# A change to a kernel

A Trainium2 kernel in Tile. Each change is traced through the code before it is run; then its result is given, and at the end why.

## The inputs

From the reference program:

~~~python
D_MODEL = 2048
BATCH = 1
SEQ = 256
DEPTH = 2
N_A_LAYERS = (DEPTH + 1) // 2
N_B_LAYERS = DEPTH - N_A_LAYERS
RET_HEADS = 8
RET_DK = D_MODEL // RET_HEADS
RET_DV = 2 * RET_DK
RET_VDIM = RET_HEADS * RET_DV
RET_CHUNK = 128
ROPE_BASE = 10000.0
GN_EPS = 1e-5
ATT_HEADS = 16
ATT_DH = D_MODEL // ATT_HEADS
MOBA_BLOCK = 256
MOBA_TOPK = 3
MOBA_QCHUNK = 16
REL_BUCKETS = 32
REL_MAX_DIST = 1024
D_FF = 4 * D_MODEL
PLE_DIM = 256
RMS_EPS = 1e-6
NEG_INF = -1e30
kernel_name = "yoco_retention_moba_hybrid"
_drawn_inputs = setup_inputs
def setup_inputs(seed: int = 0) -> dict:
    key = jax.random.key(seed)
    ks = jax.random.split(key, 20)
    f32 = jnp.float32
    def normal(k, shape, fan_in):
        return jax.random.normal(k, shape, f32) * (fan_in ** -0.5)
    def gain(k, shape):
        return 1.0 + 0.02 * jax.random.normal(k, shape, f32)
    ret_cols = 2 * D_MODEL + 2 * RET_VDIM
    return {
        "x": jax.random.normal(ks[0], (BATCH, SEQ, D_MODEL), f32),
        "p": jax.random.normal(ks[1], (DEPTH, BATCH, SEQ, PLE_DIM), f32),
        "ret_norm_g": gain(ks[2], (N_A_LAYERS, D_MODEL)),
        "ret_w_in": normal(ks[3], (N_A_LAYERS, D_MODEL, ret_cols), D_MODEL),
        "ret_w_out": normal(ks[4], (N_A_LAYERS, RET_VDIM, D_MODEL), RET_VDIM),
        "kv_norm_g": gain(ks[5], (D_MODEL,)),
        "w_kv": normal(ks[6], (D_MODEL, 2 * D_MODEL), D_MODEL),
        "att_norm_g": gain(ks[7], (N_B_LAYERS, D_MODEL)),
        "att_w_q": normal(ks[8], (N_B_LAYERS, D_MODEL, D_MODEL), D_MODEL),
        "att_w_o": normal(ks[9], (N_B_LAYERS, D_MODEL, D_MODEL), D_MODEL),
        "rel_bias": 0.5 * jax.random.normal(ks[10], (REL_BUCKETS, ATT_HEADS), f32),
        "mlp_norm_g": gain(ks[11], (DEPTH, D_MODEL)),
        "mlp_w_up": normal(ks[12], (DEPTH, D_MODEL, D_FF), D_MODEL),
        "mlp_w_down": normal(ks[13], (DEPTH, D_FF, D_MODEL), D_FF),
        "ple_norm_g": gain(ks[14], (DEPTH, D_MODEL)),
        "ple_w_up": normal(ks[15], (DEPTH, PLE_DIM, D_MODEL), PLE_DIM),
        "ple_w_gate": normal(ks[16], (DEPTH, D_MODEL, D_MODEL), D_MODEL),
        "final_norm_g": gain(ks[17], (D_MODEL,)),
    }
def setup_inputs(seed=0):
    import zlib
    import numpy as np
    out = dict(_drawn_inputs(seed))
    spreads = {}
    factors = {'kv_norm_g': 8.0,
     'att_norm_g': 8.0,
     'mlp_norm_g': 2.77,
     'ple_norm_g': 42.32,
     'final_norm_g': 8.08}
    for name, (base, spread) in spreads.items():
        noise = np.random.default_rng([zlib.crc32(name.encode()), seed]).standard_normal(out[name].shape)
        drawn = base * np.exp(spread * noise) if base else spread * noise
        out[name] = __import__('jax').numpy.asarray(drawn.astype(out[name].dtype))
    for name, factor in factors.items():
        out[name] = (out[name] * factor).astype(out[name].dtype)
    return out
~~~

## The kernel

This version passes the check below. Parts that the changes do not touch are left out, as marked.

~~~python
import math
from itertools import zip_longest
import numpy as np
import concourse.bacc as bacc
import concourse.bass as bass
import concourse.tile as tile
from concourse import mybir
from concourse.bass_utils import run_bass_kernel_spmd
F32 = mybir.dt.float32
F32R = mybir.dt.float32r
I32 = mybir.dt.int32
AF = mybir.ActivationFunctionType
ALU = mybir.AluOpType
AX = mybir.AxisListType
P = 128
S = 256
D = 2048
KD = D // P
DEPTH = 2
RH, RDK, RDV = 8, 256, 512
RV = RH * RDV
AH, DH = 16, 128
GH = 4
FF = 4 * D
FH = FF // 2
PD = 256
RMS_EPS = 1e-6
GN_EPS = 1e-5
NEG = -1e30
UC = 1024
LEAD = 4
LOOK = 4
SOON = 3
HOLD = 4
WARM = 9
FILL = 5
BR = 32
UPLEAD = 6
FAST = (3, 5, 7, 9, 11, 13)
MLP_ORDER = range(16)
RET_FAST = range(10, 16)
RET_ORDER = (0, 1, 2, 10, 3, 11, 4, 12, 5, 13, 6, 14, 7, 15, 8, 9)
RAWS = 3
RING = 3
G_RET, G_MLP0, G_PLE0, G_KV, G_ATT, G_MLP1, G_PLE1, G_FIN = range(8)
def order_a(tiles, per, lead):
    out = [(n, u) for u in range(per) for n in range(lead)]
    return out + [(n, u) for n in range(lead, tiles) for u in range(per)]
def pack(units):
    u = units.reshape(-1, 2, P, UC).transpose(0, 2, 1, 3)
    return u
def cut_a(w, lead):
    k, n = w.shape
    per, tiles = k // UC, n // P
    u = w.reshape(per, 8, P, tiles, P).transpose(3, 0, 2, 1, 4)
    u = u.reshape(tiles, per, P, UC)
    return np.stack([u[a, b] for a, b in order_a(tiles, per, lead)])
def cut_b(w):
    k, n = w.shape
    u = w.reshape(k // 256, 2, P, n // 512, 512).transpose(3, 0, 2, 1, 4)
    return u.reshape(-1, P, UC)
def cut_s(w):
    u = w.reshape(-1, 2, P, 2, 512).transpose(0, 1, 3, 2, 4).reshape(-1, 4, P, 512)[:, [0, 3, 2, 1]]
    return u.reshape(-1, 2, 2, P, 512).transpose(0, 1, 3, 2, 4).reshape(-1, P, UC)
def cut_d(w):
    u = w.reshape(4, 4, P, 2, 2, P).transpose(0, 3, 2, 4, 1, 5)
    return u.reshape(-1, P, UC)
class Core:
    def __init__(self, nc, tc, pools, io):
        self.nc, self.tc, self.io = nc, tc, io
        self.cp, self.wp, self.sp, self.pp = pools
        self.units, self.slots, self.tasks = [], [], {}
        self.pairs, self.prep, self.loaded, self.spent = [], [], 0, 0
    def begin(self, src, pair):
        s = {"first": len(self.units), "pair": len(self.pairs)}
        self.pairs.append({"src": src, "pair": pair})
        self.slots.append(s)
        return s
    def unit(self, src, j, mm):
        i = len(self.units)
        if j % 2 == 0:
            self.begin(src, j // 2)
        s = self.slots[-1]
        if i > 1:
            self.prep.append((i - (SOON if i < 12 + SOON else LOOK), lambda: self.narrow(s, j % 2)))
        self.units.append(lambda: mm(s["h"][:, j % 2], s["l"][:, j % 2]))
        return i
    def at(self, i, fn):
        self.tasks.setdefault(i, []).append(fn)
    def load(self, p):
        t = p["raw"] = self.wp.tile([P, 2, UC], F32, name="raw", tag="raw", bufs=RAWS)
        self.nc.sync.dma_start(t, self.io[p["src"]][p["pair"]])
    def loads(self):
        while self.loaded < min(len(self.pairs), self.spent + RAWS):
            self.load(self.pairs[self.loaded])
            self.loaded += 1
    def operand(self, s):
        for n in "hl":
            s[n] = self.wp.tile([P, 2, UC], F32R, name=f"w{n}", tag=f"w{n}", bufs=RING)
    def narrow(self, s, u):
        raw = self.pairs[s["pair"]]["raw"]
        if u == 0:
            self.operand(s)
        self.split(s["h"][:, u], s["l"][:, u], raw[:, u])
        self.spent += u
    def wide(self, s, src, n):
        self.operand(s)
        h, l = (s[x].rearrange("p a b -> p (a b)")[:, :n] for x in "hl")
        self.split(h, l, src.rearrange("p a b -> p (a b)")[:, :n])
    def run(self):
        for fn in self.tasks.pop(-1, []):
            fn()
        self.prep.reverse()
        for i, mm in enumerate(self.units):
            self.loads()
            while self.prep and self.prep[-1][0] <= i:
                self.prep.pop()[1]()
                self.loads()
            mm()
            for fn in self.tasks.pop(i, []):
                fn()
        while self.tasks:
            for fn in self.tasks.pop(min(self.tasks)):
                fn()
    def steps(self, i, gen, each=1):
        if not next(gen, True):
            self.at(i + 1, lambda: self.more(i + 1, gen, each))
    def more(self, i, gen, each):
        for _ in range(each):
            if next(gen, True):
                return
        self.at(i + 1, lambda: self.more(i + 1, gen, each))
    def bank(self, name, tag="mm", bufs=4):
        return self.pp.tile([P, 512], F32, name=name, tag=tag, bufs=bufs)
    def aux(self, name):
        return self.bank(name, "aux", 2)
    def slot(self, name, shape=(P, 512), dt=F32):
        return self.sp.tile(list(shape), dt, name=name, tag="s")
    def small(self, name):
        return self.slot(name, (P, S))
    def mm_a(self, ps, wh, wl, rhs, first, last, turned=False):
        mm = self.nc.tensor.matmul
        cut = [slice(k * P, (k + 1) * P) for k in range(8)]
        for low in (True, False) if turned else (False, True):
            for k, c in enumerate(cut):
                end = last and k == 7 and low != turned
                if low:
                    mm(ps[:, S:], wl[:, c], rhs[k][:, :S], start=False, stop=end)
                else:
                    mm(ps, wh[:, c], rhs[k], start=first and k == 0, stop=end)
    def phase_a(self, name, src, base, tiles, per, lead, rhs, evac):
        banks = {}
        for j, (n, u) in enumerate(order_a(tiles, per, lead)):
            def mm(wh, wl, n=n, u=u):
                if u == 0:
                    banks[n] = self.bank(f"{name}{n}", *(("y", 2) if 4 <= n < lead else ()))
                self.mm_a(banks[n], wh, wl, [rhs(u * 8 + k) for k in range(8)], u == 0, u == per - 1, u % 2 == 1)
            i = self.unit(src, base + j, mm)
            if u == per - 1:
                self.at(i, lambda n=n, i=i: self.steps(i, evac(n, banks.pop(n))))
    def phase_d(self, name, src, rhs, evac):
        banks = {}
        for u in range(4):
            for v in range(2):
                def mm(wh, wl, u=u, v=v):
                    m = self.nc.tensor.matmul
                    for n in (2 * v, 2 * v + 1):
                        if u == 0:
                            banks[n] = self.bank(f"{name}{n}")
                        ps = banks[n]
                        for j in range(4):
                            c, x = slice((4 * (n % 2) + j) * P, (4 * (n % 2) + j + 1) * P), rhs(4 * u + j)
                            m(ps, wh[:, c], x, start=u + j == 0, stop=False)
                            m(ps[:, S:], wl[:, c], x[:, :S], start=False, stop=u == 3 and j == 3)
                            if u + v + n == 0 and j == 1:
                                self.idle(FILL)
                i = self.unit(src, 2 * u + v, mm)
                if u == 3:
                    for n in (2 * v, 2 * v + 1):
                        self.at(i, lambda n=n, i=i: self.steps(i, evac(n, banks.pop(n))))
    def mm_b(self, ps, wh, wl, x, t, j, first, last):
        mm = self.nc.tensor.matmul
        c, a, b = slice(j * 512, (j + 1) * 512), slice(t * P, (t + 1) * P), slice(S + t * P, S + (t + 1) * P)
        mm(ps, x[:, a], wh[:, c], start=first, stop=False)
        mm(ps, x[:, a], wl[:, c], start=False, stop=False)
        mm(ps, x[:, b], wh[:, c], start=False, stop=last)
    def phase_b(self, name, src, base, per, rhs, evac):
        banks = []
        for u in range(per):
            def mm(wh, wl, u=u):
                if u == 0:
                    banks.extend(self.bank(f"{name}{t}_") for t in range(2))
                for j in range(2):
                    for t in range(2):
                        self.mm_b(banks[t], wh, wl, rhs(2 * u + j), t, j, u + j == 0, u == per - 1 and j == 1)
            i = self.unit(src, base + u, mm)
        self.at(i, lambda: evac(banks))
        return i
    def project(self, name, src, base, per, rhs, evac):
        for c in range(KD // 4):
            b = len(self.units)
            self.phase_b(f"{name}{c}_", src, base + c * per, per, rhs, lambda banks, c=c, i=b + per - 1: evac(c, banks, i))
    def split(self, dst_h, dst_l, src):
        self.nc.scalar.copy(dst_h, src)
        self.nc.vector.tensor_sub(dst_l, src, dst_h.bitcast(F32))
    def fold(self, dst, ps):
        self.nc.scalar.copy(dst, ps[:, :S])
        self.nc.vector.tensor_add(dst, dst, ps[:, S:])
    def scaled(self, n, g, src):
        t = self.slot(f"x{g}_{n}", dt=F32R)
        gs = self.g[:, g, n:n + 1]
        self.nc.scalar.activation(t[:, :S], src, AF.Copy, scale=gs)
        self.nc.vector.scalar_tensor_tensor(t[:, S:], src, gs, t[:, :S].bitcast(F32), op0=ALU.mult, op1=ALU.subtract)
        return t
    def scaled2(self, n, g, src):
        out = []
        for b in range(2):
            t = self.slot(f"x{g}_{n + b}", dt=F32R)
            out.append((t, src[:, b * S:(b + 1) * S], self.g[:, g, n + b:n + b + 1]))
        for t, x, gs in out:
            self.nc.scalar.activation(t[:, :S], x, AF.Copy, scale=gs)
        for t, x, gs in out:
            self.nc.vector.scalar_tensor_tensor(t[:, S:], x, gs, t[:, :S].bitcast(F32), op0=ALU.mult, op1=ALU.subtract)
        return [t for t, _, _ in out]
    def square(self, c):
        if c == 0:
            self.ssq = self.cp.tile([P, 2, KD // 4], F32, name="ssq", tag="ssq", bufs=2)
        for t in range(2):
            self.nc.scalar.activation(self.slot("sq"), self.h[c][:, t], AF.Square, accum_out=self.ssq[:, t, c:c + 1])
    def turn(self, c, a):
        ps = self.aux("xt")
        for b in range(2):
            for t in range(2):
                o, f = 2 * b + t, 2 * a + b
                self.nc.tensor.transpose(ps[:, o * P:(o + 1) * P], self.h[c][:, t, f * P:(f + 1) * P], self.ident)
        return ps
    def drip(self, c, when, gain):
        self.square(c)
        for a, i in enumerate(when):
            def first(a=a, i=i):
                ps = self.turn(c, a)
                def second():
                    n = 4 * c + 2 * a
                    self.xx[n], self.xx[n + 1] = self.scaled2(n, gain, ps)
                self.at(i + 1, second)
            self.at(i, first)
    def finish(self, c, i, gains):
        self.square(c)
        st = {}
        def turn():
            for a in range(2):
                st[a] = self.turn(c, a)
        def split(f, g, xs):
            n, b = 4 * c + f, f % 2
            xs[n] = self.scaled(n, g, st[f // 2][:, b * S:(b + 1) * S])
# ... lines 256 to 260 left out
    def rsqrt(self, dst, src, eps, n, scale=1.0):
        v = self.nc.vector
        a = self.cp.tile([P, n], F32, name="rs_a", tag="rs_a", bufs=2)
        y = self.cp.tile([P, n], F32, name="rs_y", tag="rs_y", bufs=2)
        w = self.cp.tile([P, n], F32, name="rs_w", tag="rs_w", bufs=2)
        v.tensor_scalar(a, src, scale, eps, op0=ALU.mult, op1=ALU.add)
        v.tensor_single_scalar(y.bitcast(I32), a.bitcast(I32), 1, ALU.logical_shift_right)
        v.tensor_scalar(y.bitcast(I32), y.bitcast(I32), -1, 0x5F3759DF, op0=ALU.mult, op1=ALU.add)
        for c in (3.0, 12.0, 768.0):
            v.tensor_mul(w, y, y)
            v.tensor_mul(w, w, a)
            v.scalar_tensor_tensor(y, w, c, y, op0=ALU.subtract, op1=ALU.mult)
        if dst is None:
            return y
        v.tensor_scalar_mul(dst, y, -1.0 / 8192.0)
    def stats_a(self):
        m = self.cp.tile([P, 2], F32, name="ms", tag="ms", bufs=2)
        self.nc.vector.reduce_sum(m, self.ssq, axis=AX.X)
        self.nc.vector.tensor_scalar_mul(m, m, 1.0 / D)
        self.rn = self.cp.tile([P, 2], F32, name="rn", tag="rn", bufs=2)
        self.rsqrt(self.rn, m, RMS_EPS, 2)
    def spread(self, r):
        ps = self.aux("rb")
        for t in range(2):
            self.nc.tensor.matmul(ps[:, t * P:(t + 1) * P], r[:, t:t + 1].to_broadcast([P, P]), self.ident, start=True, stop=True)
        rb = self.cp.tile([P, S], F32, name="rb", tag="rb", bufs=1)
        self.nc.scalar.copy(rb, ps[:, :S])
        return rb
    def stats_b(self):
        self.rb = self.spread(self.rn)
    def start(self):
        nc, cp, io = self.nc, self.cp, self.io
        self.g = cp.tile([P, 8, KD], F32, name="g")
        nc.scalar.dma_start(self.g, io["gains"])
        warm = cp.tile([P, 2], F32, name="warm")
        nc.vector.memset(warm, 0.0)
        nc.scalar.activation(warm, warm, AF.Silu)
        self.warm(WARM)
        self.h = [cp.tile([P, 2, 512], F32, name=f"h{c}") for c in range(KD // 4)]
        self.xt = [self.slot("xt", (P, 2, S)) for _ in range(KD // 2)]
        raw = self.wp.tile([P, 2, UC], F32, name="raw0", tag="raw", bufs=RAWS)
        first = io["ret_in"][0]
        dma = nc.sync.dma_start
        def load_x(q):
            dma(self.xt[q], io["xt"][:, 2 * q:2 * q + 2])
# ... lines 306 to 313 left out
        raw2 = self.pairs[1]["raw"] = self.wp.tile([P, 2, UC], F32, name="raw2", tag="raw", bufs=RAWS)
# ... lines 315 to 322 left out
        self.ident = cp.tile([P, P], F32, name="ident")
# ... lines 324 to 326 left out
        self.xx = {}
# ... lines 328 to 343 left out
    def warm(self, n):
        self.zero = self.slot("zero", dt=F32R)
        self.nc.vector.memset(self.zero.bitcast(F32), 0.0)
        self.idle(n)
    def idle(self, n):
        ps = self.bank("warm", "y", 2)
        for _ in range(n):
            self.nc.tensor.matmul(ps, self.zero[:, :P], self.zero, start=True, stop=True)
    def start_x(self, n):
        self.xx[n] = self.scaled(n, G_RET, self.xt[n // 2][:, n % 2])
    def load_h(self, c):
        self.nc.sync.dma_start(self.h[c], self.io["xn"][:, :, c * 512:(c + 1) * 512])
    def rot_tables(self):
        r = self.rb[:, None, :].to_broadcast([P, 2, S])
        self.nc.vector.tensor_mul(self.cs, self.cs, r)
    def rotate(self, raw, name):
        v = self.nc.vector
        t1, t2 = self.slot(name + "c", (P, 2, S)), self.slot(name + "s", (P, 2, S))
# ... lines 362 to 373 left out
    def retention(self):
        nc = self.nc
        mm = nc.tensor.matmul
        x, ot = {}, {}
        first = len(self.units)
# ... lines 379 to 386 left out
        for hd in range(RH):
            b, st = len(self.units), {}
            def dec(st=st, hd=hd):
                st["dec"] = self.slot("dec", (P, 384))
                nc.sync.dma_start(st["dec"], self.io["decay"][hd])
            self.at(b, dec)
            def evac_qk(n, ps, st=st, hd=hd):
                nm = "qk"[n // 2]
                if n % 2 == 0:
                    st[nm + "r"] = self.slot(nm + "r", (P, 2, S))
                self.fold(st[nm + "r"][:, n % 2], ps)
                yield
                if n % 2:
                    for _ in range(0 if hd else 8):
                        yield
                    st[nm] = self.rotate(st.pop(nm + "r"), nm)
# ... lines 403 to 425 left out
            def evac_v(banks, st=st):
                st["v"] = self.natural(banks, self.rn)
            self.phase_b(f"v{hd}_", "ret_in", hd * 24 + 8, KD // 2, lambda k: self.xx[k], evac_v)
            def values(st=st):
# ... lines 430 to 439 left out
                mv = self.cp.tile([P, 2, 2], F32, name="mv", tag="mv", bufs=2)
                for t in range(2):
                    bs = self.cp.tile([P, 6], F32, name="bs", tag="bs", bufs=2)
                    nc.vector.bn_stats(bs, ys[t])
                    nc.vector.bn_aggr(mv[:, t], bs)
                r = self.cp.tile([P, 2], F32, name="gr", tag="gr", bufs=2)
# ... lines 446 to 452 left out
            def evac_g(banks, st=st):
                for t in range(2):
                    gs = self.slot("gs")
                    nc.scalar.activation(gs, banks[t], AF.Silu, scale=self.rn[:, t:t + 1])
                    nc.vector.tensor_mul(gs, gs, st["y"][t])
                    st["y"][t] = gs
            self.phase_b(f"g{hd}_", "ret_in", hd * 24 + 16, KD // 2, lambda k: self.xx[k], evac_g)
            def turn(q, c, st=st):
                ps = self.aux("tr")
                for a in range(2):
                    for t in range(2):
                        nc.tensor.transpose(ps[:, (2 * a + t) * P:(2 * a + t + 1) * P], st["y"][t][:, (c + a) * P:(c + a + 1) * P], self.ident)
                yield
                if q in RET_FAST:
                    z = self.slot("z")
                    nc.scalar.copy(z, ps)
                    ps = z
                    yield
                parts = [self.block(x, ot, 2 * q, ps[:, :S], q in RET_FAST), self.block(x, ot, 2 * q + 1, ps[:, S:], False)]
                if q in RET_FAST:
                    parts.append(self.combine(x, q, ps))
                yield from self.both(parts)
            for c in range(2):
                self.at(b + 25 + c, lambda c=c, q=2 * hd + c, i=b + 25 + c, turn=turn: self.steps(i, turn(q, 2 * c)))
        for g in range(2):
            self.sweep(f"ret_out{g}_", "ret_out", g * RV // 256, RET_ORDER, RET_FAST, x, g, ((1, 2), (3, 4)) if g else ((3, 4), (5, 6)), G_MLP0)
    def add(self, gains):
        def evac(c, banks, i):
            for t in range(2):
                self.nc.vector.tensor_add(self.h[c][:, t], self.h[c][:, t], banks[t])
            self.finish(c, i, gains)
        return evac
    def natural(self, banks, r):
        hi, lo = [], []
        for t in range(2):
            a, b = self.slot("vh", dt=F32R), self.slot("vl", dt=F32R)
            sc = r[:, t:t + 1]
            self.nc.scalar.activation(a, banks[t], AF.Copy, scale=sc)
            self.nc.vector.scalar_tensor_tensor(b, banks[t], sc, a.bitcast(F32), op0=ALU.mult, op1=ALU.subtract)
            hi.append(a)
            lo.append(b)
        return hi, lo
    def both(self, gens):
        for _ in zip_longest(*gens):
            yield
    def block(self, x, st, k, src, half):
        if half:
            if st.get("c") is None:
                st["c"] = self.slot("ac", (P, 4, P), F32R)
                h, l = st["c"][:, 0], st["c"][:, 1]
            else:
                h, l = st["c"][:, 2], st["c"][:, 3]
                st["c"] = None
            src = src[:, :P]
            x[k, 0] = h, l
        else:
            z = self.slot("a", dt=F32R)
            h, l = z[:, :S], z[:, S:]
            for t in range(2):
                x[k, t] = z[:, t * P:(t + 1) * P], z[:, S + t * P:S + (t + 1) * P]
        self.nc.scalar.copy(h, src)
        yield
        self.nc.vector.tensor_sub(l, src, h.bitcast(F32))
        yield
    def combine(self, x, q, src):
        v = self.nc.vector
        z = src.rearrange("p (b c) -> p b c", b=4)
        f = self.slot("sf", (P, 4, P))
        v.tensor_sub(f[:, 0:2], z[:, 0::3], z[:, 1:2].to_broadcast([P, 2, P]))
        v.tensor_add(f[:, 2], f[:, 1], z[:, 0])
        v.tensor_sub(f[:, 3], z[:, 2], f[:, 2])
        yield
        h, l = self.slot("sh", dt=F32R), self.slot("sl", dt=F32R)
        f = f.rearrange("p a b -> p (a b)")
        self.nc.scalar.copy(h, f)
        yield
        self.nc.vector.tensor_sub(l, f, h.bitcast(F32))
        for n, name in enumerate(("S3", "S1", "S2", "S4")):
            x[q, name] = h[:, n * P:(n + 1) * P], l[:, n * P:(n + 1) * P]
        yield
    def sweep(self, name, src, first, order, fast, x, g, when, gain, rows=None):
        banks, left = {}, {}
        tags = {"P1": "y", "P5": "y", "Q6": "aux", "Q7": "aux"}
        def add(s, ops):
            for bank, _, _ in ops:
                left[bank] = left.get(bank, 0) + 1
            def mm():
                h, l = (s[n].rearrange("p a (b c) -> p (a b) c", b=2) for n in "hl")
                m = self.nc.tensor.matmul
                for bank, which, j in ops:
                    start = bank not in banks
                    if start:
                        banks[bank] = self.bank(f"{name}{bank}_", *((tags[bank], 2) if bank in tags else ()))
                    left[bank] -= 1
                    ps, (xh, xl) = banks[bank], x[which]
                    m(ps, xh, h[:, j], start=start, stop=False)
                    m(ps, xh, l[:, j], start=False, stop=False)
                    m(ps, xl, h[:, j], start=False, stop=left[bank] == 0)
            self.units.append(mm)
            return len(self.units) - 1
        for n, q in enumerate(order):
            a, b, due = 2 * q, 2 * q + 1, self.slots[-1 if n else -2]["first"]
            s = self.begin(src, first + q)
            if q in fast:
                add(s, [("C01", (q, "S4"), 1), ("C00", (b, 0), 2), ("P1", (a, 0), 0)])
                t = {"first": len(self.units), "pair": s["pair"]}
                self.slots.append(t)
                e = add(t, [("P5", (q, "S1"), 0), ("Q6", (q, "S2"), 1), ("C10", (b, 1), 2), ("Q7", (q, "S3"), 3)])
                self.prep.append((due, lambda s=s, t=t: self.sums(s, t)))
                self.prep.append((due, lambda s=s: self.corner(s)))
                self.prep.append((s["first"], lambda t=t: self.wide(t, t["t"], 2 * UC)))
            else:
                for r in range(2):
                    i = add(s, [(f"C{r}{c}", (k, r), j) for c, ks in ((0, ((a, 0), (b, 2))), (1, ((a, 3), (b, 1)))) for k, j in ks])
                self.prep.append((due, lambda s=s: self.whole(s)))
        last = when is not None and g == 1
        self.at(i - 1, lambda: self.collect(banks, g, 0, rows))
        self.at(i, lambda: self.collect(banks, g, 1, rows))
        for fn, u in zip(self.shared(banks, g, rows), (e + 1, e + 2) + ((i, i) if last else (i + 1, i + 2))):
            self.at(u, fn)
        if when is not None:
            def end():
                for c in range(2):
                    self.drip(2 * g + c, [i + k for k in when[c]], gain)
            self.at(i if last else i + 2, end)
    def accumulate(self, h, src, t, rows, sign=1):
        v = self.nc.vector
        if rows:
            c = t if sign > 0 else 2 + t
            v.scalar_tensor_tensor(h, src, rows["r2"][:, c:c + 1], h, op0=ALU.mult, op1=ALU.add)
        else:
            (v.tensor_add if sign > 0 else v.tensor_sub)(h, h, src)
    def collect(self, banks, g, t, rows):
        for c in range(2):
            self.accumulate(self.h[2 * g + c][:, t], banks[f"C{t}{c}"], t, rows)
    def shared(self, banks, g, rows):
        v = self.nc.vector
        z = {}
        def into(t, c, src, sign=1):
            self.accumulate(self.h[2 * g + c][:, t], src, t, rows, sign)
        def one():
            z["q"], z["u"] = self.slot("q"), self.slot("u")
            self.nc.scalar.copy(z["q"], banks["P1"])
            into(0, 0, z["q"])
        def two():
            v.tensor_sub(z["q"], z["q"], banks["Q6"])
            v.tensor_add(z["u"], z["q"], banks["P5"])
            into(0, 1, z["u"], -1)
        def three():
            v.tensor_add(z["q"], z["q"], banks["Q7"])
            into(1, 0, z["q"])
        def four():
            v.tensor_add(z["q"], z["q"], banks["P5"])
            into(1, 1, z["q"], -1)
        return [one, two, three, four]
    def whole(self, s):
        self.wide(s, self.pairs[s["pair"]]["raw"], 2 * UC)
        self.spent += 1
    def corner(self, s):
        self.wide(s, self.pairs[s["pair"]]["raw"], 3 * UC // 2)
        self.spent += 1
    def sums(self, s, t):
        v = self.nc.vector
        t["t"] = self.wp.tile([P, 2, UC], F32, name="tsum", tag="tsum")
        r, o = (z.rearrange("p a (b c) -> p (a b) c", b=2) for z in (self.pairs[s["pair"]]["raw"], t["t"]))
        v.tensor_add(o[:, 0::3], r[:, 0:2], r[:, 3:4].to_broadcast([P, 2, 512]))
        v.tensor_add(o[:, 1], o[:, 0], r[:, 1])
        v.tensor_add(o[:, 2], o[:, 1], r[:, 2])
    def mlp(self, layer, gains):
        nc = self.nc
        v = nc.vector
        st = {}
        b = len(self.units)
        def rows():
            st["r2"] = self.cp.tile([P, 4], F32, name="r2", tag="r2", bufs=2)
            v.tensor_mul(st["r2"][:, :2], self.rn, self.rn)
            v.tensor_scalar_mul(st["r2"][:, 2:], st["r2"][:, :2], -1.0)
        self.at(b + 4, self.stats_a)
        self.at(b + 6, rows)
        x, pair = {}, {}
        for half in range(2):
            def evac_up(n, ps, half=half):
                q = n // 2
                if n % 2 == 0:
                    pair[q] = self.slot("t", (P, 2, S))
                t = pair[q][:, n % 2]
                self.fold(t, ps)
                yield
                v.scalar_tensor_tensor(t, t, 0.0, t, op0=ALU.max, op1=ALU.mult)
                parts = []
                if n % 2:
                    z = pair.pop(q)
                    if q in FAST:
                        parts.append(self.combine(x, q, z.rearrange("p a b -> p (a b)")))
                        next(parts[0])
                yield
                yield from self.both([self.block(x, st, n, t, q in FAST and n % 2 == 0)] + parts)
            self.phase_a(f"up{half}_", f"mlp_up{layer}", half * 64, 32, 2, 1 if half else UPLEAD, lambda k: self.xx[k], evac_up)
            for g in range(2):
                when = (((2, 3), (5, 7)) if g else ((3, 4), (5, 6))) if half else None
                self.sweep(f"dn{half}{g}_", f"mlp_dn{layer}", (half * 2 + g) * FH // 256, MLP_ORDER, FAST, x, g, when, gains[0], st)
    def ple(self, layer, gains):
        nc = self.nc
        b = len(self.units)
        st = {"up": {}}
        def hold():
            self.xx = {}
        self.at(b + 2, lambda: st.update(x=self.xx))
        self.at(b + 11, hold)
        def load_p():
            st["p"] = self.slot("p", (P, 2, S))
            nc.sync.dma_start(st["p"], self.io["pt"][layer])
        def split_p():
            st["ph"], st["pl"] = self.slot("ph", (P, 2, S), F32R), self.slot("pl", (P, 2, S), F32R)
            self.split(st["ph"], st["pl"], st.pop("p"))
        self.at(b - 10, load_p)
        self.at(b - 6, split_p)
        for c in range(4):
            def mm(wh, wl, c=c):
                for t in range(2):
                    ps = self.bank(f"pu{c}_{t}")
                    for j in range(2):
                        x = st["ph"][:, j, t * P:(t + 1) * P], st["pl"][:, j, t * P:(t + 1) * P]
                        w = wh[:, j * 512:(j + 1) * 512], wl[:, j * 512:(j + 1) * 512]
                        for n, (a, b) in enumerate(((0, 0), (0, 1), (1, 0))):
                            nc.tensor.matmul(ps, x[a], w[b], start=j + n == 0, stop=j == 1 and n == 2)
                    st["up"][c, t] = self.slot(f"pu{c}_{t}")
                    nc.scalar.copy(st["up"][c, t], ps)
            self.unit(f"ple_up{layer}", c, mm)
        self.at(b + 4, self.stats_a)
        def evac(c, banks, i):
            rn = self.rn
            def gate(t):
                s = self.slot("gt")
                nc.scalar.activation(s, banks[t], AF.Sigmoid, scale=rn[:, t:t + 1])
                nc.vector.tensor_mul(s, s, st["up"][c, t])
                nc.vector.tensor_add(self.h[c][:, t], self.h[c][:, t], s)
            def rest():
                gate(1)
                self.finish(c, i + 1, gains)
            gate(0)
            self.at(i + 1, rest)
        if gains != [G_FIN]:
            self.project(f"gt{layer}_", f"ple_gate{layer}", 0, KD // 2, lambda k: st["x"][k], evac)
            return
        self.last(st, f"ple_gate{layer}")
    def last(self, st, src):
        nc = self.nc
        per, hold = KD // 2, HOLD
        b = len(self.units)
        fin = {"ssq": {}}
        def gains():
            for c in range(4):
                fin["g", c] = self.slot(f"gf{c}")
                row = self.io["gfin"]
                nc.sync.dma_start(fin["g", c], bass.AP(tensor=row.tensor, offset=row.offset + c * 512, ap=[[0, P], [1, 512]]))
        self.at(b, gains)
        def flip():
            for c in range(4):
                nc.vector.tensor_scalar_mul(fin["g", c], fin["g", c], -1.0 / 8192.0)
        self.at(b + 4, flip)
        def gate(c, t, bank, cuts=1):
# ... lines 715 to 717 left out
            if c == 0:
                fin["ssq"][t] = self.cp.tile([P, 4 + t], F32, name=f"fssq{t}")
# ... lines 720 to 724 left out
                nc.vector.tensor_mul(s[:, p], s[:, p], st["up"][c, t][:, p])
                nc.vector.tensor_add(h[:, p], h[:, p], s[:, p])
                nc.scalar.activation(self.slot("sq")[:, p], h[:, p], AF.Square, accum_out=fin["ssq"][t][:, c + i:c + i + 1])
            if cuts == 1:
                nc.vector.tensor_mul(h, h, fin["g", c])
        def evac(c, banks, i):
            if c == 0:
                fin["rn"] = self.rn
            for t in range(2):
                gate(c, t, banks[t])
        for c in range(3):
            self.phase_b(f"gl{c}_", src, c * per, per, lambda k: st["x"][k], lambda banks, c=c: evac(c, banks, 0))
        banks, held = [], []
        def mm(wh, wl, u):
            if u == 0:
                banks.extend(self.bank(f"gl3_{t}_") for t in range(2))
            held.append((u, wh, wl))
            if per - hold <= u < per - 1:
                return
            for t in range(2):
                for v, h, l in held:
                    for j in range(2):
                        self.mm_b(banks[t], h, l, st["x"][2 * v + j], t, j, v + j == 0, v == per - 1 and j == 1)
                if u == per - 1:
                    if t:
                        gate(3, 1, banks[1], 2)
                        for c in (0, 2, 3):
                            scale(0, c)
                        norm(1)
                        for c in (0, 1, 3, 2):
                            scale(1, c)
                    else:
                        gate(3, 0, banks[0])
                        norm(0)
            held.clear()
        def norm(t):
            m = self.cp.tile([P, 1], F32, name=f"fm{t}")
            nc.vector.reduce_sum(m, fin["ssq"][t], axis=AX.X)
            fin["r", t] = self.rsqrt(None, m, RMS_EPS, 1, 1.0 / D)
        def scale(t, c):
            r = fin["r", t]
            h = self.h[c][:, t]
            if (t, c) == (1, 3):
                nc.vector.scalar_tensor_tensor(h, h, r, fin["g", c], op0=ALU.mult, op1=ALU.mult)
            elif c == 0:
                nc.vector.tensor_scalar_mul(h, h, r)
            else:
                nc.scalar.activation(h, h, AF.Copy, scale=r)
            q = nc.scalar if (t, c) == (1, 2) else nc.sync
            q.dma_start(self.io["out"][t * P:(t + 1) * P, c * 512:(c + 1) * 512], h)
        for u in range(per):
            self.unit(src, 3 * per + u, lambda wh, wl, u=u: mm(wh, wl, u))
    def bias_rows(self, i):
        nc, cp, io = self.nc, self.cp, self.io
        st = {}
        def load():
            st["rb"] = cp.tile([33, AH], F32, name="relb")
            nc.vector.memset(st["rb"][32:33], NEG)
            nc.sync.dma_start(st["rb"][:32], io["rel_bias"])
            st["oh"] = self.slot("oh", (33, 384))
            nc.sync.dma_start(st["oh"], io["onehot"])
        def rows():
            ps = self.aux("bv")
            nc.tensor.matmul(ps[:AH, :384], st["rb"], st["oh"], start=True, stop=True)
            st["bv"] = self.slot("bv", (AH, 384))
            nc.vector.tensor_copy(st["bv"], ps[:AH, :384])
        def store():
            nc.scalar.dma_start(io["bvec"], st["bv"][:, None, :].to_broadcast([AH, BR, 384]))
# ... lines 793 to 795 left out
    def attention(self):
        nc = self.nc
        mm = nc.tensor.matmul
        first = len(self.units)
# ... lines 800 to 802 left out
        def q_scale():
            sc["s"] = self.cp.tile([P, 2], F32, name="qs")
            nc.vector.tensor_scalar_mul(sc["s"], self.rn, DH ** -0.5)
        self.at(first + 8, q_scale)
        self.ot = {}
        for g in range(AH // GH):
            b, st = len(self.units), {}
            def table(st=st, g=g):
                st["T"] = []
                bv = self.io["bvec"]
                for j in range(0, GH, 2):
                    t = self.slot("T", (P, 2, S))
                    for q in range(0, P, BR):
                        src = bass.AP(tensor=bv.tensor, offset=bv.offset + (g * GH + j) * BR * 384 + 127 - q, ap=[[383, BR], [BR * 384, 2], [1, S]])
                        nc.sync.dma_start(t[q:q + BR], src)
                    st["T"] += [t[:, 0], t[:, 1]]
            self.at(b, table)
            def evac_k(n, ps, st=st):
                t = self.small("kt")
                self.fold(t, ps)
                yield
                yield
                nc.vector.tensor_mul(t, t, self.rb)
                x = self.slot("kx", dt=F32R)
                self.split(x[:, :S], x[:, S:], t)
                st["k", n] = x
            def evac_q(n, ps, st=st):
                t = self.small("qt")
                self.fold(t, ps)
                yield
                x = self.slot("qx", dt=F32R)
                self.split(x[:, :S], x[:, S:], t)
                st["q", n] = x
            self.phase_a(f"ak{g}_", "att", g * 24, GH, 2, LEAD if g == 0 else 1, lambda k: self.xx[k], evac_k)
            self.phase_a(f"aq{g}_", "att", g * 24 + 8, GH, 2, 1, lambda k: self.x2[k], evac_q)
            def logits(j, st=st):
# ... lines 839 to 848 left out
                mx = self.cp.tile([P, 2], F32, name="mx", tag="mx", bufs=2)
                sm = self.cp.tile([P, 2], F32, name="sm", tag="sm", bufs=2)
# ... lines 851 to 861 left out
            def turn(j, st=st):
                p = st.pop(("p", j))
                ps = self.aux("pt")
                for i, (c, o) in enumerate(((0, 0), (1, 1), (2, 2))):
                    nc.tensor.transpose(ps[:, o * P:(o + 1) * P], p[:, c * P:(c + 1) * P], self.ident)
                st["t", j] = []
                for c in (slice(0, S), slice(S, 384)):
                    n = c.stop - c.start
                    x = self.slot("px", (P, 2 * n), F32R)
                    self.split(x[:, :n], x[:, n:], ps[:, c])
                    st["t", j].append(x)
            def evac_v(banks, st=st):
                st["v"] = self.natural(banks, self.rn)
# ... lines 875 to 894 left out
def program(nc, io):
    with tile.TileContext(nc) as tc, tc.manual_schedule(), \
            tc.tile_pool(name="const", bufs=1) as cp, tc.tile_pool(name="w", bufs=1) as wp, \
            tc.tile_pool(name="slots", bufs=61) as sp, \
            tc.tile_pool(name="psum", bufs=1, space=bass.MemoryType.PSUM) as pp, \
            tc.tile_pool(name="dram", bufs=1, space=bass.MemoryType.DRAM) as dp:
        io["bvec"] = dp.tile([AH, BR, 384], F32, name="bvec")
        c = Core(nc, tc, (cp, wp, sp, pp), io)
        c.at(-1, c.start)
        c.retention()
        c.x2 = {}
        c.bias_rows(len(c.units) + 10)
        c.mlp(0, [G_PLE0])
        c.ple(0, [G_KV, G_ATT])
        c.attention()
        c.mlp(1, [G_PLE1])
        c.ple(1, [G_FIN])
        c.run()
def shape_constants():
    f = np.float32
    half = RDK // 2
# ... lines 916 to 929 left out
def kernel(x, p, ret_norm_g, ret_w_in, ret_w_out, kv_norm_g, w_kv, att_norm_g, att_w_q, att_w_o,
# ... lines 931 to 933 left out
    gains = np.stack([arr(g) for g in (ret_norm_g[0], mlp_norm_g[0], ple_norm_g[0], kv_norm_g, att_norm_g[0],
                                       mlp_norm_g[1], ple_norm_g[1], final_norm_g)])
    w_in, w_kv, w_q = arr(ret_w_in)[0], arr(w_kv), arr(att_w_q)[0]
    parts = []
    for h in range(RH):
        q, k = h * RDK, D + h * RDK
        v, g = 2 * D + h * RDV, 2 * D + RV + h * RDV
        qk = np.concatenate([w_in[:, q:q + RDK], w_in[:, k:k + RDK]], 1)
        parts += [cut_a(qk, 1) if h else cut_d(qk), cut_b(w_in[:, v:v + RDV]), cut_b(w_in[:, g:g + RDV])]
    data = {"ret_in": pack(np.concatenate(parts))}
    parts = []
    for g in range(AH // GH):
        c = slice(g * GH * DH, (g + 1) * GH * DH)
        parts += [cut_a(w_kv[:, :D][:, c], LEAD if g == 0 else 1), cut_a(w_q[:, c], 1), cut_b(w_kv[:, D:][:, c])]
    data["att"] = pack(np.concatenate(parts))
    out = arr(ret_w_out)[0]
    data["ret_out"] = pack(np.concatenate([cut_s(out[:, :1024]), cut_s(out[:, 1024:])]))
    data["att_o"] = pack(cut_b(arr(att_w_o)[0]))
    for i in range(DEPTH):
        up, dn = arr(mlp_w_up)[i], arr(mlp_w_down)[i]
        data[f"mlp_up{i}"] = pack(np.concatenate([cut_a(up[:, :FH], UPLEAD), cut_a(up[:, FH:], 1)]))
        parts = [cut_s(dn[:FH, :1024]), cut_s(dn[:FH, 1024:]), cut_s(dn[FH:, :1024]), cut_s(dn[FH:, 1024:])]
        data[f"mlp_dn{i}"] = pack(np.concatenate(parts))
        data[f"ple_up{i}"] = pack(cut_b(arr(ple_w_up)[i]))
        data[f"ple_gate{i}"] = pack(cut_b(arr(ple_w_gate)[i]))
    data["xt"] = x[0].T.reshape(KD, P, S).transpose(1, 0, 2)
    data["xn"] = x[0].reshape(2, P, D).transpose(1, 0, 2)
    data["gfin"] = arr(final_norm_g)[None]
    data["pt"] = p[:, 0].transpose(0, 2, 1).reshape(DEPTH, 2, P, S).transpose(0, 2, 1, 3)
    data["gains"] = gains.reshape(8, KD, P).transpose(2, 0, 1)
    data["rel_bias"] = rel_bias
    data.update(shape_constants())
    data = {k: np.ascontiguousarray(a) for k, a in data.items()}
    nc = bacc.Bacc("TRN2", target_bir_lowering=False, num_devices=1, dynamic_dma_scratch_size=1024)
    io = {k: nc.dram_tensor(k, a.shape, F32, kind="ExternalInput").ap() for k, a in data.items()}
    io["out"] = nc.dram_tensor("out", (S, D), F32, kind="ExternalOutput").ap()
# ... lines 970 to 973 left out
~~~

## The check

Each version is built for the chip and then run in the instruction-level simulator with its race detector on. The run must end, and the outputs must be finite and agree with the reference within bounds. A version can fail by a data race, a semaphore race, a deadlock, NaN or inf, wrong values, a read of memory that it has not written, or a refusal by the build. The simulator fills memory that was never written with NaN and refuses most reads of bytes that still belong to an earlier tile. Tile gives a tile its slot at its first write; tiles of one tag take their slots in the order in which the code first writes them, while other ready work may be reordered; a deadlock over slots is found when the kernel is built. The race detector takes semaphore waits and drains, with what follows from them, as order. Queue order serves between TensorE's matmuls and transposes, except in the row-tile case below; on another engine it does not order a compute instruction's write after an earlier compute instruction's read, whatever the distance. It also counts as data races, when nothing orders them, two engines on one PSUM bank and 32-partition quadrant, reads included; two matmuls from different row tiles of one tiling mode into one bank and quadrant; and two Pool instructions in which different Q7 cores both read or both write the same 16 partitions, the cores being counted from each operand's start partition. A wait on an engine's compute instruction covers its earlier compute instructions. Most reads of SBUF or PSUM bytes last written under another tensor's name are refused, padding included.

## Change 1, to the kernel above

~~~diff
--- before.py
+++ after.py
@@ -22,7 +22,6 @@
 AH, DH = 16, 128
 GH = 4
 FF = 4 * D
-FH = FF // 2
 PD = 256
 RMS_EPS = 1e-6
 GN_EPS = 1e-5
@@ -36,8 +35,9 @@
 FILL = 5
 BR = 32
 UPLEAD = 6
-FAST = (3, 5, 7, 9, 11, 13)
-MLP_ORDER = range(16)
+PART = 16
+MIX = (0, 1, 2, 3, 4)
+LAST = (3, 4, 6)
 RET_FAST = range(10, 16)
 RET_ORDER = (0, 1, 2, 10, 3, 11, 4, 12, 5, 13, 6, 14, 7, 15, 8, 9)
 RAWS = 3
@@ -76,13 +76,14 @@
         self.pairs.append({"src": src, "pair": pair})
         self.slots.append(s)
         return s
-    def unit(self, src, j, mm):
+    def unit(self, src, j, mm, ahead=None):
         i = len(self.units)
         if j % 2 == 0:
             self.begin(src, j // 2)
         s = self.slots[-1]
         if i > 1:
-            self.prep.append((i - (SOON if i < 12 + SOON else LOOK), lambda: self.narrow(s, j % 2)))
+            due = self.slots[-1 - ahead]["first"] if ahead else i - (SOON if i < 12 + SOON else LOOK)
+            self.prep.append((due, lambda: self.narrow(s, j % 2)))
         self.units.append(lambda: mm(s["h"][:, j % 2], s["l"][:, j % 2]))
         return i
     def at(self, i, fn):
@@ -103,10 +104,17 @@
             self.operand(s)
         self.split(s["h"][:, u], s["l"][:, u], raw[:, u])
         self.spent += u
+    def high(self, s, src, n):
+        self.operand(s)
+        self.nc.scalar.copy(s["h"].rearrange("p a b -> p (a b)")[:, :n], src.rearrange("p a b -> p (a b)")[:, :n])
+    def low(self, s, src, n):
+        h, l, w = (x.rearrange("p a b -> p (a b)")[:, :n] for x in (s["h"], s["l"], src))
+        self.nc.vector.tensor_sub(l, w, h.bitcast(F32))
     def wide(self, s, src, n):
-        self.operand(s)
-        h, l = (s[x].rearrange("p a b -> p (a b)")[:, :n] for x in "hl")
-        self.split(h, l, src.rearrange("p a b -> p (a b)")[:, :n])
+        self.high(s, src, n)
+        self.low(s, src, n)
+    def raw(self, s):
+        return self.pairs[s["pair"]]["raw"]
     def run(self):
         for fn in self.tasks.pop(-1, []):
             fn()
@@ -148,14 +156,14 @@
                     mm(ps[:, S:], wl[:, c], rhs[k][:, :S], start=False, stop=end)
                 else:
                     mm(ps, wh[:, c], rhs[k], start=first and k == 0, stop=end)
-    def phase_a(self, name, src, base, tiles, per, lead, rhs, evac):
+    def phase_a(self, name, src, base, tiles, per, lead, rhs, evac, ahead=None):
         banks = {}
         for j, (n, u) in enumerate(order_a(tiles, per, lead)):
             def mm(wh, wl, n=n, u=u):
                 if u == 0:
                     banks[n] = self.bank(f"{name}{n}", *(("y", 2) if 4 <= n < lead else ()))
                 self.mm_a(banks[n], wh, wl, [rhs(u * 8 + k) for k in range(8)], u == 0, u == per - 1, u % 2 == 1)
-            i = self.unit(src, base + j, mm)
+            i = self.unit(src, base + j, mm, ahead)
             if u == per - 1:
                 self.at(i, lambda n=n, i=i: self.steps(i, evac(n, banks.pop(n))))
     def phase_d(self, name, src, rhs, evac):
@@ -283,7 +291,7 @@
         ps = self.aux("rb")
         for t in range(2):
             self.nc.tensor.matmul(ps[:, t * P:(t + 1) * P], r[:, t:t + 1].to_broadcast([P, P]), self.ident, start=True, stop=True)
-        rb = self.cp.tile([P, S], F32, name="rb", tag="rb", bufs=1)
+        rb = self.slot("rb", (P, S))
         self.nc.scalar.copy(rb, ps[:, :S])
         return rb
     def stats_b(self):
@@ -475,7 +483,8 @@
             for c in range(2):
                 self.at(b + 25 + c, lambda c=c, q=2 * hd + c, i=b + 25 + c, turn=turn: self.steps(i, turn(q, 2 * c)))
         for g in range(2):
-            self.sweep(f"ret_out{g}_", "ret_out", g * RV // 256, RET_ORDER, RET_FAST, x, g, ((1, 2), (3, 4)) if g else ((3, 4), (5, 6)), G_MLP0)
+            for _ in self.sweep(f"ret_out{g}_", "ret_out", g * RV // 256, 0, RET_ORDER, RET_FAST, x, g, ((1, 2), (3, 4)) if g else ((3, 4), (5, 6)), G_MLP0):
+                pass
     def add(self, gains):
         def evac(c, banks, i):
             for t in range(2):
@@ -530,9 +539,11 @@
         for n, name in enumerate(("S3", "S1", "S2", "S4")):
             x[q, name] = h[:, n * P:(n + 1) * P], l[:, n * P:(n + 1) * P]
         yield
-    def sweep(self, name, src, first, order, fast, x, g, when, gain, rows=None):
+    def sweep(self, name, src, first, base, order, fast, x, g, when, gain, rows=None, mixed=False):
         banks, left = {}, {}
         tags = {"P1": "y", "P5": "y", "Q6": "aux", "Q7": "aux"}
+        if mixed:
+            tags["C11"] = "y"
         def add(s, ops):
             for bank, _, _ in ops:
                 left[bank] = left.get(bank, 0) + 1
@@ -551,24 +562,34 @@
             self.units.append(mm)
             return len(self.units) - 1
         for n, q in enumerate(order):
-            a, b, due = 2 * q, 2 * q + 1, self.slots[-1 if n else -2]["first"]
-            s = self.begin(src, first + q)
+            a, b = 2 * q, 2 * q + 1
+            s = self.begin(src, first + q - base)
+            back = [z["first"] for z in self.slots[-3:-1]]
+            due = back[0] if mixed or n == 0 else back[1]
             if q in fast:
                 add(s, [("C01", (q, "S4"), 1), ("C00", (b, 0), 2), ("P1", (a, 0), 0)])
                 t = {"first": len(self.units), "pair": s["pair"]}
                 self.slots.append(t)
                 e = add(t, [("P5", (q, "S1"), 0), ("Q6", (q, "S2"), 1), ("C10", (b, 1), 2), ("Q7", (q, "S3"), 3)])
-                self.prep.append((due, lambda s=s, t=t: self.sums(s, t)))
-                self.prep.append((due, lambda s=s: self.corner(s)))
-                self.prep.append((s["first"], lambda t=t: self.wide(t, t["t"], 2 * UC)))
+                if mixed:
+                    self.prep.append((due, lambda s=s: self.high(s, self.raw(s), 3 * UC // 2)))
+                    self.prep.append((due, lambda s=s, t=t: self.sums(s, t)))
+                    self.prep.append((back[1], lambda s=s: self.corner(s, False)))
+                    self.prep.append((back[1], lambda t=t: self.wide(t, t["t"], 2 * UC)))
+                else:
+                    self.prep.append((due, lambda s=s, t=t: self.sums(s, t)))
+                    self.prep.append((due, lambda s=s: self.corner(s)))
+                    self.prep.append((s["first"], lambda t=t: self.wide(t, t["t"], 2 * UC)))
             else:
                 for r in range(2):
                     i = add(s, [(f"C{r}{c}", (k, r), j) for c, ks in ((0, ((a, 0), (b, 2))), (1, ((a, 3), (b, 1)))) for k, j in ks])
                 self.prep.append((due, lambda s=s: self.whole(s)))
+            yield
         last = when is not None and g == 1
-        self.at(i - 1, lambda: self.collect(banks, g, 0, rows))
+        self.at(i if mixed else i - 1, lambda: self.collect(banks, g, 0, rows))
         self.at(i, lambda: self.collect(banks, g, 1, rows))
-        for fn, u in zip(self.shared(banks, g, rows), (e + 1, e + 2) + ((i, i) if last else (i + 1, i + 2))):
+        late = (e + 3, e + 4) if mixed else (i, i) if last else (i + 1, i + 2)
+        for fn, u in zip(self.shared(banks, g, rows), (e + 1, e + 2) + late):
             self.at(u, fn)
         if when is not None:
             def end():
@@ -608,8 +629,10 @@
     def whole(self, s):
         self.wide(s, self.pairs[s["pair"]]["raw"], 2 * UC)
         self.spent += 1
-    def corner(self, s):
-        self.wide(s, self.pairs[s["pair"]]["raw"], 3 * UC // 2)
+    def corner(self, s, both=True):
+        if both:
+            self.high(s, self.raw(s), 3 * UC // 2)
+        self.low(s, self.raw(s), 3 * UC // 2)
         self.spent += 1
     def sums(self, s, t):
         v = self.nc.vector
@@ -630,27 +653,39 @@
         self.at(b + 4, self.stats_a)
         self.at(b + 6, rows)
         x, pair = {}, {}
-        for half in range(2):
-            def evac_up(n, ps, half=half):
-                q = n // 2
-                if n % 2 == 0:
-                    pair[q] = self.slot("t", (P, 2, S))
-                t = pair[q][:, n % 2]
-                self.fold(t, ps)
-                yield
-                v.scalar_tensor_tensor(t, t, 0.0, t, op0=ALU.max, op1=ALU.mult)
-                parts = []
-                if n % 2:
-                    z = pair.pop(q)
-                    if q in FAST:
-                        parts.append(self.combine(x, q, z.rearrange("p a b -> p (a b)")))
-                        next(parts[0])
-                yield
-                yield from self.both([self.block(x, st, n, t, q in FAST and n % 2 == 0)] + parts)
-            self.phase_a(f"up{half}_", f"mlp_up{layer}", half * 64, 32, 2, 1 if half else UPLEAD, lambda k: self.xx[k], evac_up)
+        tiles, blocks = FF // P, FF // 256
+        fast = [q for q in range(blocks) if q % (PART // 2) in (MIX if q < blocks - PART // 2 else LAST)]
+        def evac_up(n, ps):
+            q = n // 2
+            if n % 2 == 0:
+                pair[q] = self.slot("t", (P, 2, S))
+            t = pair[q][:, n % 2]
+            self.fold(t, ps)
+            yield
+            nc.scalar.activation(t, t, AF.Relu)
+            nc.scalar.activation(t, t, AF.Square)
+            gens = [self.block(x, st, n, t, q in fast and n % 2 == 0)]
+            if n % 2:
+                z = pair.pop(q)
+                if q in fast:
+                    gens.append(self.combine(x, q, z.rearrange("p a b -> p (a b)")))
+            yield from self.both(gens)
+        up, dn = f"mlp_up{layer}", f"mlp_dn{layer}"
+        def x_up(k):
+            return self.xx[k]
+        self.phase_a("up0_", up, 0, PART, 2, UPLEAD, x_up, evac_up)
+        for part in range(tiles // PART):
+            last = part == tiles // PART - 1
+            b = part * PART // 2
             for g in range(2):
-                when = (((2, 3), (5, 7)) if g else ((3, 4), (5, 6))) if half else None
-                self.sweep(f"dn{half}{g}_", f"mlp_dn{layer}", (half * 2 + g) * FH // 256, MLP_ORDER, FAST, x, g, when, gains[0], st)
+                when = (((2, 3), (5, 7)) if g else ((3, 4), (5, 6))) if last else None
+                sw = self.sweep(f"dn{part}{g}_", dn, (part * 2 + g) * PART // 2, b, range(b, b + PART // 2), fast, x, g, when, gains[0], st, not last)
+                for p in range(PART // 2):
+                    if not last:
+                        n = (part + 1) * PART + g * PART // 2 + p
+                        self.phase_a(f"up{n}_", up, 2 * n, 1, 2, 1, x_up, lambda _, ps, n=n: evac_up(n, ps), 2)
+                    next(sw)
+                next(sw, None)
     def ple(self, layer, gains):
         nc = self.nc
         b = len(self.units)
@@ -951,8 +986,8 @@
     data["att_o"] = pack(cut_b(arr(att_w_o)[0]))
     for i in range(DEPTH):
         up, dn = arr(mlp_w_up)[i], arr(mlp_w_down)[i]
-        data[f"mlp_up{i}"] = pack(np.concatenate([cut_a(up[:, :FH], UPLEAD), cut_a(up[:, FH:], 1)]))
-        parts = [cut_s(dn[:FH, :1024]), cut_s(dn[:FH, 1024:]), cut_s(dn[FH:, :1024]), cut_s(dn[FH:, 1024:])]
+        data[f"mlp_up{i}"] = pack(np.concatenate([cut_a(up[:, :PART * P], UPLEAD), cut_a(up[:, PART * P:], 1)]))
+        parts = [cut_s(dn[k:k + PART * P, c:c + 1024]) for k in range(0, FF, PART * P) for c in (0, 1024)]
         data[f"mlp_dn{i}"] = pack(np.concatenate(parts))
         data[f"ple_up{i}"] = pack(cut_b(arr(ple_w_up)[i]))
         data[f"ple_gate{i}"] = pack(cut_b(arr(ple_w_gate)[i]))
~~~

### Trace

1. Hunks in order.
   - Constants: `FH`, `FAST` and `MLP_ORDER` go; `PART=16`, `MIX`, `LAST` come.
   - `unit`/`phase_a`: an `ahead` argument changes the prep due time.
   - `high`/`low` split `wide`; `wh`/`wl` come from `operand`.
   - `rb` moves from the const pool to tag `s` (61 slots of 2 KiB).
   - Retention iterates `sweep`, now a generator with `base` and `mixed`; `C11` may use PSUM tag `y`.
   - `corner` gains `both`.
   - `mlp` runs four parts of 16 tiles, interleaving the next part's up tiles; ScalarE Relu and Square replace one VectorE op.
   - Host packing follows `PART`.

2. Do the indices and the packing agree? FF/P = 64 tiles. `cut_a(up[:, :2048], 6)` gives 32 units, in the order that `order_a(16,2,6)` walks. The rest uses lead 1, so its order is natural and tile n sits at 32+2(n-16)=2n, which is the base passed. n = (part+1)*16+g*8+p runs 16..31, 32..47, 48..63. For down, `first + q - base` is (2·part+g)·8 + 0..7. `cut_s` of [2048,1024] gives 8 pairs, ordered by k then c. All agree. Retention passes base 0, with positional arguments in the new order.

3. Operand ring of 3. Number the units of one mixed sweep: U_p at 4p, 4p+1; S_p at 4p+2; T_p at 4p+3. For U_p, `self.slots[-3]` is S_{p-1}, due 4p-2: live S_{p-1}, T_{p-1}, U_p, three. `back` for S_p is [T_{p-1}, U_p]: `high` and `sums` at 4p-1, live T_{p-1}, U_p, S_p. At 4p `corner(s, False)` and `wide(t)`: live U_p, S_p, T_p. Three each time.

4. Non-fast middle and end. W5 is due at T4 (19): T4, U5, W5. U6 at 20: U5, W5, U6. W6 at 22: W5, U6, W6. W7 at 26 likewise. Next sweep: U0' at 28 gives U7, W7, U0'; S0' at 30 gives W7, U0', S0'. Entry from `up0_`, with mixed base b: U0 is due b-4, when the slots at b-4 and b-2 are also live, three.

5. Last part, not mixed: W0 is due at U7: U7, W7, W0. S4 follows T3 directly, due T3.first; T3's `wide` read `tsum` at S3, so the single tsum buffer is free. Exit to `ple`: with ple base B, S6 is at B-4, T6 at B-3, W7 at B-2. The ple narrow is due B-4. But `run` pops in list order, and W7's `whole` before it is due B-3. So it runs at B-3, after S6's matmuls: T6, W7, ple. Three again.

6. Are raw tiles present when read? `spent` rises in pair order (narrow u=1, corner, whole), and `loads` keeps three ahead. `high(S_p)` runs after U_p's second narrow, so its pair is loaded. `spent` rises only after `low`, whose read precedes the overwriting load in code. `operand` makes wl early, but `low` writes it before T's `wide`, so tag order is kept. h's bytes are written by `high` before `low` reads them.

7. PSUM. Mixed: mm holds C01, C00, C10 and one up bank, four. The up bank is folded at its second unit. Tag y has P1, P5, C11 on two slots. With e=19, `one` reads P1 at e+1=20; C11 is first written by W5's second unit, 23=e+4. P5 is last read by `four` in tasks after unit 23. So C11 takes P1's slot, with its last reader already in the code. The next P1 is at the next S0' and P5 at T0', after `four` and `collect` at i=31. Closed by `(e + 1, e + 2) + late`. Non-rotating reuse is needed for mm; the long-lived `xx` tiles among short ones in tag s already require it.

8. Aux. Q6 and Q7 are read by `two` (e+2) and `three` (e+3). In the last part e=i-2: `two` at i, `three` at i+1 for g=0. The drips turn at i+3..i+6 and their seconds end at i+7. The next sweep's first fast block is offset 3: S3 at i+7, T3 at i+8, which needs both aux banks. Both have been read after unit i+7. For g=1, tasks at i run as collect, two, three, four, end, in appended order; `one` was at i-1.

9. Does every x exist before use? Tile 15 folds at b-1; x[15] is written within a few units and read at p=7. Tile 31 folds at U7 of g=1 and is read 7 blocks into the next part. Keys are global q in both `combine` and `sweep`, and `fast` holds global q. Halves through `st["c"]` pair q4 with q8: the tile merely lives longer. Fast blocks number 18, so pairs close.

10. `evac_up` drops the early `next(parts[0])`; the first step of `both` starts block and combine after both activations, and for odd n the other half of `z` was squared earlier. Relu then Square equals max(t,0)·t; the operands are SBUF F32, legal on ScalarE. The Trainium skill's page "ScalarE: Activation LUTs" gives relu and square the tightest budget, 1 ULP, so values hold. Up matmuls read `self.xx`; the MLP's own sweeps schedule `drip` only in the last part, which has no up tiles.

11. Slots of tag s in the MLP. Part 0: 5 fast need 5 (a) + 10 (sh, sl) + 3 (ac); 3 non-fast need 6: 24. By the end of g=0, q8..q11 add 4+8+2=14. With 16 xx that is 54, plus t and sf, about 57. In g=1 T0' frees three while one tile per block arrives. The old half held 20+21+16=57 before temporaries, so this stays below 61 and no worse.

12. `rb` in tag s: written by `scalar.copy` over [P,256] before its readers. It fits the 2 KiB slot; the const pool shrinks 1 KiB. It occupies one slot throughout attention's `evac_k`: xx 16, x2 16, ot up to 12 while x2 lives, T 2, k 4, q 4, about 55 with rb, plus v and temporaries of the previous group. Parts of attention, scores and start are left out, so the exact peak cannot be formed; a shortage would be a slot deadlock.

13. h updates: the mixed `collect` of both t at i and `shared` at e+1..e+4 touch h on tracked tiles, with `r2` made at mlp base+6. More blocks use the seven-product form (18 of 32 against 12 of 32), still with h/l splits, so rounding grows only slightly.

14. Weighing: no certain fault was found. The riskiest new access is C11 in tag y, closed by `one` at e+1 against the first C11 write at e+4. The remaining doubt is the extra rb slot in attention, then precision. The forecast is a pass.

Verdict before the run: it passes the check (chance of passing: 85 in 100).

### Result

The version passed the check.

## Why change 1 passed

A near version deadlocked:

~~~text
DeadlockException: Deadlock detected!
Tile xt_11253 (needed by I-11254, InstMatmult from kernel.py::243) is waiting for a slot of tag 'aux' of pool 'psum' (bufs=2); all of that tag's slots are held by dn31_Q6__11242, dn31_Q7__11249.
If the tiles on a line above must be live at the same time, raise bufs= for their tag or give some of them another tag.
  line 1005, in kernel: program(nc, io)
  line 931, in program: with tile.TileContext(nc) as tc, tc.manual_schedule(), \
~~~

From that version to this one:

~~~diff
--- before.py
+++ after.py
@@ -38,5 +38,5 @@
 PART = 16
 MIX = (0, 1, 2, 3, 4)
-LAST = (1, 3, 5)
+LAST = (3, 4, 6)
 RET_FAST = range(10, 16)
 RET_ORDER = (0, 1, 2, 10, 3, 11, 4, 12, 5, 13, 6, 14, 7, 15, 8, 9)
~~~

The fragile place is PSUM tag `aux`, two slots, at the border between the last part's two sweeps. `Q6` and `Q7` take both slots in the first fast block's second unit and keep them until that sweep's shared reads, because later fast blocks still accumulate into them. Meanwhile the g=0 sweep's drip turns run after units i+3 to i+6.

With `LAST = (3, 4, 6)`, three two-unit blocks and S3 come first, so T3 is unit i+8. The last turn's `second` runs at i+7, and both slots can be free in time.

With `LAST = (1, 3, 5)`, T1 is unit i+4. The turn at i+4 follows it immediately. Its transpose is the waiting `InstMatmult` I-11254. `dn31_Q6__11242` and `dn31_Q7__11249` hold the tag, and `xt_11253` comes just after Q7's three matmuls. The remaining Q6 and Q7 matmuls stand behind that transpose on TensorE, so neither bank can be finished, read and freed. The earlier `xt` from i+3 is not in the cycle, since its readers need nothing from Q7.

The slot rule comes from the message and the stated checker rules; the unit counts come from the code.

On a chip. No chip run of this version is shown, and a pass in the simulator leaves that open.

The trace in hindsight. The forecast was right. Step 8 decided it: it set the turns at i+3..i+6, their last reads at i+7 and T3 at i+8, which is exactly what the near version breaks.

Step 11 says "one tile per block arrives" in g=1. False for the first pair: q12 is fast and brings `a`, `sh` and `sl`, three tiles over two blocks (its `ac` half shares q11's tile). Only q13 to q15 bring one per block.

Step 12 rested on left-out attention lines, and its "ot up to 12" was a guess. The pass settles for the build that the extra `rb` slot causes no deadlock; it also settles the precision doubt for these inputs. Neither result says anything about speed.

To carry over. When a change moves which blocks of a sweep are fast, count units from the previous sweep's end to the first unit that takes both `aux` banks, and check that every turn scheduled across that border is issued and read before it.
